# A change to a kernel

A Trainium2 kernel in raw Bass. Each change is traced through the code before it is run; then its result is given, and at the end why.

## The inputs

From the reference program:

~~~python
D_MODEL = 1024
BATCH = 1
SEQ = 256
DEPTH = 2
N_EVEN = (DEPTH + 1) // 2
N_ODD = DEPTH // 2
EPS = 1e-6
CONF_WIDTH = D_MODEL // 2
CONF_KERNEL = 31
LRU_WIDTH = D_MODEL // 2
LRU_HEADS = 8
LRU_HEAD_DIM = LRU_WIDTH // LRU_HEADS
LRU_CONV = 4
LRU_C = 8.0
AB_IN = 2 * CONF_WIDTH + 2 * LRU_WIDTH
AB_OUT = CONF_WIDTH + LRU_WIDTH
ML_HEADS = 8
ML_V_DIM = D_MODEL
ML_HEAD_V = ML_V_DIM // ML_HEADS
ML_HEAD_QK = ML_HEAD_V // 2
ML_QK_DIM = ML_HEADS * ML_HEAD_QK
ML_CHUNK = 64
ML_IN = 2 * ML_QK_DIM + 2 * ML_V_DIM + 2 * ML_HEADS
D_FF = int(math.ceil(8 * D_MODEL / 3 / 256)) * 256
GRID_W = 64
CTX_LEN = 256
N_Q_HEADS = 8
N_KV_HEADS = 2
GQA_GROUP = N_Q_HEADS // N_KV_HEADS
HEAD_DIM = 64
WINDOW = 128
ATT_BLOCK = 128
ROPE_BASE = 10000.0
Q_DIM = N_Q_HEADS * HEAD_DIM
KV_DIM = N_KV_HEADS * HEAD_DIM
SG_GROUPS = 8
SG_HEAD = 64
SG_WIDTH = SG_GROUPS * SG_HEAD
SG_CHUNK = 128
EVEN_IN = Q_DIM + 2 * KV_DIM + 2 * SG_WIDTH
EVEN_MIX = Q_DIM + SG_WIDTH
CONV_WIDTH = D_MODEL
def setup_inputs(seed=0):
    out = dict(first_inputs(seed))
    for name, value in second_inputs(seed + 1).items():
        if name != "x":
            out[name + "_2"] = value
    return out
def setup_inputs(seed=0):
    import zlib
    import numpy as np
    out = dict(_drawn_inputs(seed))
    spreads = {}
    factors = {'lru_b_a': 8.0,
     'lru_b_x': 8.0,
     'ctx_2': 6.314,
     'c_ctx_2': 2.826,
     'b_ada_2': 2.928,
     'g_norm2_2': 3.016,
     'attn_sink_2': 8.0,
     'g_sgu_2': 6.092,
     'b_spatial_2': 6.629,
     'b_router_group_2': 8.0,
     'b_router_expert_2': 8.0}
    for name, (base, spread) in spreads.items():
        noise = np.random.default_rng([zlib.crc32(name.encode()), seed]).standard_normal(out[name].shape)
        drawn = base * np.exp(spread * noise) if base else spread * noise
        out[name] = __import__('jax').numpy.asarray(drawn.astype(out[name].dtype))
    for name, factor in factors.items():
        out[name] = (out[name] * factor).astype(out[name].dtype)
    return out
~~~

## The kernel

This version passes the check below. Parts that the changes do not touch are left out, as marked.

~~~python
from contextlib import ExitStack
import concourse.bass as bass
from concourse import mybir
F32 = mybir.dt.float32
ALU = mybir.AluOpType
ACT = mybir.ActivationFunctionType
AX = mybir.AxisListType.X
P = 128
D = 1024
KT = D // P
T = 256
TT = T // P
DFF = 2816
FT = DFF // P
CH = 512
RING = 6
SLOT = KT * CH
# ... lines 18 to 23 left out
HEADS = 8
# ... lines 25 to 59 left out
class Turns:
    def __init__(self, engine):
        self.engine, self.given, self.taken = engine, {}, {}
    def give(self, instruction, sem):
        instruction.then_inc(sem, 1)
        self.given[sem] = self.given.get(sem, 0) + 1
    def take(self, sem, n=1):
        self.taken[sem] = self.taken.get(sem, 0) + n
        self.engine.wait_ge(sem, self.taken[sem])
    def own(self, sem, but=0):
        if self.given[sem] > but:
            self.engine.wait_ge(sem, self.given[sem] - but)
def build(nc, a, out):
    with ExitStack() as ctx:
# ... lines 74 to 77 left out
        ring = sb("ring", [P, RING, SLOT])
# ... lines 79 to 81 left out
        work = sb("work", [P, WORK])
# ... lines 83 to 85 left out
        ones = sb("ones", [P, P])
# ... lines 87 to 94 left out
        silu_c = sb("silu_c", [P, KT, 2])
        ada = sb("ada", [P, 2, 48, 2])
        scale_g = sb("scale_g", [P, 5, KT])
        rstd = sb("rstd", [P, T])
# ... lines 99 to 103 left out
        tmp = sb("tmp", [P, 2, T])
        crowd = ctx.enter_context(nc.sbuf_tensor("crowd", [P, 1], mybir.dt.int32))
        ps = ctx.enter_context(nc.psum_tensor("ps", [P, 8, 512], F32))
# ... lines 107 to 112 left out
        def region(at, *shape, n=P):
            size = 1
            for s in shape:
                size *= s
            assert at + size <= WORK
            w = work[0:n, at:at + size]
            if len(shape) == 2:
                return w.rearrange("p (a b) -> p a b", a=shape[0])
            return w
# ... lines 122 to 128 left out
        ones_row = ones[32:33, :]
# ... lines 130 to 135 left out
        den_a = region(6276, HTL, T)
        bx = region(7300, HTL, T)
# ... lines 138 to 143 stand in the diff
        k_m = region(1024, HTL, T)
        v_m = region(2048, TT, D)
# ... lines 146 to 148 left out
        dexp = region(8960, 2, 384)
        pm = region(9728, 2, 384)
# ... lines 151 to 166 left out
        pt = region(9728, 2, 2 * T)
# ... lines 168 to 198 left out
        slot_loaded = [sem(f"slot{s}_loaded") for s in range(RING)]
        tiles_act = sem("tiles_for_act")
        tiles_dve = sem("tiles_for_dve")
        memsets = sem("memsets_done")
        vchain = sem("vector_step_done")
        achain = sem("scalar_step_done")
# ... lines 205 to 211 stand in the diff
                 "k_ctx k_rope_read q_rope_read rotated scores_read maxima exps probs pt_ready att_out logits_read "
                 "router_max router_exp router_done router_gap router_gexp cgate cvalue bgate "
                 "htok_ready chosen_ready crowd_ready").split()
        S = {n: sem(n) for n in names}
# ... lines 216 to 218 left out
        chunks = []
        def chunk(src, nk=KT, cols=CH):
# ... lines 221 to 235 stand in the diff
                    chunk(a["w_ff_down"][l, c, :, k0:k0 + nk, :], nk=nk)
# ... lines 237 to 244 stand in the diff
        chunk(a["w_even_kv"], cols=256)
        for c in range(3):
            chunk(a["w_even"][c])
        for c in range(2):
            chunk(a["w_even_out"][c])
        moe_first = [len(chunks)]
        for n in range(3 * NEXP):
            chunk(None)
        for c in (2, 4, 3, 5, 0, 1):
            chunk(a["w_odd"][c])
        for c in range(2):
            chunk(a["w_odd_out"][c])
        moe_first.append(len(chunks))
# ... lines 258 to 263 stand in the diff
        block = ctx.enter_context(nc.Block())
        @block.tensor
        def _(pe):
# ... lines 267 to 272 stand in the diff
                if owner[b] is not None:
                    pe.wait_ge(*owner[b])
            def close_bank(b, last, full, free, reads=1):
                turn.give(last, full)
                bank_of[full].append(b)
                freed[free] = freed.get(free, 0) + reads
                owner[b] = (free, freed[free])
            def next_bank():
                state["bank"] = (state["bank"] + 1) % 4
                open_bank(state["bank"])
                return state["bank"]
            def stat_bank():
                state["stat"] ^= 1
                open_bank(4 + state["stat"])
                return 4 + state["stat"]
            def next_chunk():
                n = state["chunk"]
                state["chunk"] += 1
                pe.wait_ge(slot_loaded[n % RING], 16 * (n // RING + 1))
                _, nk, cols = chunks[n]
                return n, ring[:, n % RING, 0:nk * cols].rearrange("p (k c) -> p k c", k=nk)
            def release(n, full):
                released[n] = (full, turn.given[full])
            def product(w, m, rhs, full, free, ready=None, nready=KT):
# ... lines 297 to 303 left out
                close_bank(b, last, full, free)
                return b
            def dense(rhs, full, free, ready=None, nready=KT):
                n, w = next_chunk()
                for m in range(w.shape[2] // P):
                    product(w, m, rhs, full, free, ready, nready)
                    ready = None
                release(n, full)
            def stats(n=KT):
                b = stat_bank()
                for k in range(n):
# ... lines 315 to 329 stand in the diff
            close_bank(b, mm(ps[:, b, 0:HALF], ones_row, rowv("g_sgu"), start=True, stop=True),
                       tiles_act, S["rows_spread"])
            b = stat_bank()
            close_bank(b, mm(ps[:, b, 0:8], ones_row, rowv("sink"), start=True, stop=True),
                       tiles_act, S["rows_spread"])
            stats()
            dense(h, tiles_act, S["glu_gate"], S["h_ready"])
# ... lines 337 to 345 stand in the diff
                for g in range(2):
# ... lines 347 to 354 stand in the diff
                last = mm(ps[:, b, 0:T], ones[:], cv[:, j, :], start=(j == 0), stop=(j == HTL - 1))
            close_bank(b, last, tiles_dve, S["ln_mean"])
            stats(HTL)
            def project_norm(src, nready):
                dense(src, tiles_act, S["proj_copied"], S["mixed"], nready)
# ... lines 360 to 366 stand in the diff
                    ng, wg = next_chunk()
                    nu, wu = next_chunk()
                    for m in range(wg.shape[2] // P):
                        gate_bank.append(product(wg, m, h, tiles_act, S["ffn_gate_read"], ready))
                        ready = None
# ... lines 372 to 378 stand in the diff
                        n, w = next_chunk()
                        nk = w.shape[1]
                        for m in range(4):
                            for k in range(k0, k0 + nk):
                                if c == 0 and m == 0:
                                    turn.take(S["hidden"])
                                last = mm(ps[:, m, 0:T], w[:, k - k0, m * P:(m + 1) * P], ff[:, k, :],
                                          start=(k == 0), stop=(k == FT - 1))
                            if k0 + nk == FT:
                                close_bank(m, last, tiles_act, S["proj_copied"])
                        if k0 + nk < FT:
                            turn.give(last, down_part)
# ... lines 391 to 397 stand in the diff
            b = stat_bank()
            for t in range(TT):
# ... lines 400 to 403 left out
            close_bank(b, last, tiles_dve, S["gates_tok"])
            for c in range(2):
                dense(h, tiles_act, S["mo"])
            turn.take(S["gates_tok"])
            b = stat_bank()
# ... lines 409 to 412 left out
            close_bank(b, last, tiles_dve, S["gates_head"])
            for c in range(2):
                n, w = next_chunk()
                for t in range(TT):
                    b = next_bank()
                    for k in range(KT):
                        mm(ps[:, b, :], h[:, k, t * P:(t + 1) * P], w[:, k, :], start=(k == 0), stop=False)
# ... lines 420 to 427 stand in the diff
                last = nc.tensor.transpose(ps[:, b, 8 * t:8 * t + 8], ghead[:, 0, t * P:(t + 1) * P],
                                           ident[0:8, 0:8])
            close_bank(b, last, tiles_dve, S["acol_ready"])
            def head_scores(n):
                b = next_bank()
                close_bank(b, mm(ps[:, b, 0:T], sel8[:, n, :], ghead[:, 2, :], start=True, stop=True),
                           tiles_dve, S["exponents"])
                b = next_bank()
                lo = 64 * (n % 2)
                kk, qq = k_m[lo:lo + 64, n // 2, :], q_m[lo:lo + 64, n // 2, :]
                mm(ps[:, b, 0:T], kk[:, 0:P], qq, start=True, stop=True)
                close_bank(b, mm(ps[:, b, T:T + P], kk[:, P:T], qq[:, P:T], start=True, stop=True),
                           tiles_dve, S["weighted"])
            turn.take(S["gate_expm"])
            turn.take(S["mq"], 4)
# ... lines 443 to 453 stand in the diff
                close_bank(7, mm(ps[:, 7, P:T], ones[:], pm[:, n % 2, T:T + P], start=False, stop=True,
                                 skip_group_check=True), tiles_act, S["den_read"])
                open_bank(6)
                mm(ps[:, 6, 0:T], v_m[:, 0, n * P:(n + 1) * P], pm[:, n % 2, 0:T], start=True, stop=False,
                   skip_group_check=True)
                close_bank(6, mm(ps[:, 6, P:T], v_m[:, 1, n * P:(n + 1) * P], pm[:, n % 2, T:T + P],
                                 start=False, stop=True, skip_group_check=True), tiles_dve, S["head_out"])
            for n in range(HEADS):
                turn.take(S["squares"])
                b = stat_bank()
# ... lines 464 to 470 stand in the diff
            product(w, 0, hc, tiles_act, S["kraw_ready"], S["hc_ready"])
            product(w, 0, h, tiles_act, S["kraw_ready"], S["h_ready"])
            b = next_bank()
            for t in range(4):
                src = hc if t < 2 else h
                for k in range(KT):
                    last = mm(ps[:, b, t * P:(t + 1) * P], src[:, k, (t % 2) * P:(t % 2 + 1) * P],
                              w[:, k, P:2 * P], start=(k == 0), stop=(k == KT - 1))
            close_bank(b, last, tiles_act, S["vals"])
            release(n, tiles_act)
            dense(h, tiles_act, S["qraw_ready"])
# ... lines 482 to 499 left out
            for j in range(HTL):
                b = next_bank()
                close_bank(b, mm(ps[:, b, 0:T], perm[:, 0, :], q_a[:, j, :], start=True, stop=True),
                           tiles_dve, S["q_rope_read"])
            def att_scores(i):
                n, t = i // 2, i % 2
                lo = 64 * (n % 2)
                b = next_bank()
                close_bank(b, mm(ps[:, b, :], q_a[lo:lo + 64, n // 2, t * P:(t + 1) * P], kd[lo:lo + 64, n // 4, :],
                                 start=True, stop=True), tiles_dve, S["scores_read"])
# ... lines 510 to 525 stand in the diff
                    open_bank(b)
                lo = 64 * (n % 2)
                for k in range(4):
                    last = mm(ps[lo:lo + 64, b, t * P:(t + 1) * P], v_a[:, k, 64 * (n // 4):64 * (n // 4) + 64],
                              pt[:, i % 2, k * P:(k + 1) * P], start=(k == 0), stop=(k == 3))
                if i % 4 == 3:
                    close_bank(b, last, tiles_act, S["att_out"])
# ... lines 533 to 602 left out
            def all_tokens(e_, first):
                with pe.Fori(0, NEXP // 2) as i:
                    for e in range(2):
# ... lines 606 to 609 left out
                        mm(ps[:, 3, P:T], ones[:], dg[:, e, P:T], start=True, stop=True).then_inc(e_["row_full"], 1)
                        pe.wait_ge(slot_loaded[slots[0]], 16 * i + loads[0])
                        pe.wait_ge(slot_loaded[slots[1]], 16 * i + loads[1])
# ... lines 613 to 623 left out
                        pe.wait_ge(slot_loaded[slots[2]], 16 * i + loads[2])
# ... lines 625 to 641 left out
            def gathered_tokens(e_, first):
                gather(e_, 0)
                with pe.Fori(0, NEXP // 2) as i:
                    pe.wait_ge(e_["xg_ready"], 2 * i + 2)
                    for e in range(2):
                        slots, loads, (wg, wu, _) = matrices(first, e)
                        for j, w in enumerate((wg, wu)):
                            pe.wait_ge(slot_loaded[slots[j]], 16 * i + loads[j])
# ... lines 650 to 658 left out
                    for e in range(2):
                        slots, loads, (_, _, wd) = matrices(first, e)
                        pe.wait_ge(slot_loaded[slots[2]], 16 * i + loads[2])
# ... lines 662 to 682 left out
            ready = S["h_ready"]
            for free, full in (("cgate", tiles_act), ("cvalue", tiles_dve)) * 2 + (("bgate", tiles_act),) * 2:
                dense(h, full, S[free], ready)
                ready = None
# ... lines 687 to 691 left out
        def _(sp):
            for dst, src in ((vec[:], a["vec"]), (con[:], a["con"]), (misc[32:33, :], a["row"]), (misc[0:8, 0:SELS], a["sel"]), (gw[:], a["gate_w"]),
                             (rw[:], a["router_w"]), (wsp[:], a["w_sp"]), (bsp[:], a["b_sp"])):
                sp.dma_start(dst, src).then_inc(consts_loaded, 16)
            def load(n):
                if n >= RING:
                    sp.wait_ge(*released[n - RING])
                put(n)
            def put(n):
                src, nk, cols = chunks[n]
                sp.dma_start(ring[:, n % RING, 0:nk * cols].rearrange("p (k c) -> p k c", k=nk), src).then_inc(
                    slot_loaded[n % RING], 16)
            def load_experts(l):
# ... lines 705 to 707 left out
                for j, (w, e) in enumerate(order):
                    n = first + j
                    sp.wait_ge(*released[n - RING])
                    sp.dma_start(ring[:, n % RING, :], weights[w][l, e]).then_inc(slot_loaded[n % RING], 16)
                sp.wait_ge(S["crowd_ready"], l + 1)
                most = sp.value_load(crowd[0:1, 0:1])
                def rest(done):
                    with sp.Fori(0, NEXP // 2 - 1) as i:
                        for j, (w, e) in enumerate(order):
                            s_, per, at = done(w, e)
                            sp.wait_ge(s_, per * i + at)
                            slot = (first + j) % RING
                            sp.dma_start(ring[:, slot, :], weights[w][l, 2 * i + (2 + e)]).then_inc(
# ... lines 721 to 739 left out
        def _(pool):
            for dst, value in ((ones[:], 1.0), (bd[:], 0.0), (cpad[:, :, 0:CK - 1], 0.0), (rpad[:, :, 0:LK - 1], 0.0),
                               (eps[:], EPS), (zeros[:], 0.0)):
                nc.gpsimd.memset(dst, value).then_inc(memsets, 1)
        @block.scalar
        def _(act):
            turn = Turns(act)
            where = iter(bank_of[tiles_act])
            def A(out_, in_, f, bias=0.0, scale=1.0, **kw):
                return nc.scalar.activation(out_, in_, f, bias=bias, scale=scale, **kw)
            def tile():
                turn.take(tiles_act)
                return ps[:, next(where), :]
            def squares(src, ready=None, n=KT):
                for k in range(n):
                    if ready is not None:
                        turn.take(ready)
                    turn.give(A(sq[:, k, :], src[:, k, :], ACT.Square), S["squares"])
# ... lines 758 to 765 stand in the diff
                for half in range(2):
                    act.dma_start(bd[64 * half:64 * half + 64, g, :, 64 * half:64 * half + 64],
                                  a["lru_w"][g, half]).then_inc(blocks_loaded, 16)
            act.wait_ge(consts_loaded, 16 * 8)
            turn.give(A(silu_c[:], v("c").rearrange("p (a b) -> p a b", b=2), ACT.Sigmoid), S["c_sigmoid"])
            turn.give(A(sgu_g[:], tile()[:, 0:HALF], ACT.Copy), S["rows_spread"])
            turn.give(A(sink[:], tile()[:, 0:8], ACT.Copy), S["rows_spread"])
# ... lines 773 to 776 left out
            for j in range(HTL):
                turn.give(A(sgate[:, j, :], tile()[:, 0:T], ACT.Sigmoid, bias=b_in[:, 4 + j:5 + j]), S["glu_gate"])
            for j in range(HTL):
                turn.give(A(rpad[:, j, LK - 1:], tile()[:, 0:T], ACT.Identity, bias=b_in[:, 12 + j:13 + j]),
                          S["rec_in"])
# ... lines 782 to 789 stand in the diff
            turn.take(S["lam_abs"])
            turn.give(A(lamt[:, 4:8], lamt[:, 0:4], ACT.Exp, scale=-1.0), achain)
            turn.own(achain)
            turn.give(A(lamt[:, 8:12], lamt[:, 4:8], ACT.Ln, bias=1.0), S["lam_ln"])
            turn.take(S["lam_rate"])
            turn.own(S["lru_gate"])
            for j in range(HTL):
                last = A(th[:, j, :], th[:, j, :], ACT.Tanh, scale=lamt[:, 16 + j:17 + j])
# ... lines 798 to 824 stand in the diff
            for j in range(HTL):
                turn.give(A(q_m[:, j, :], tile()[:, 0:T], ACT.Identity, bias=mb[:, j:j + 1]), S["mq"])
            turn.take(S["kb_scaled"])
            for j in range(HTL):
                turn.give(A(k_m[:, j, :], tile()[:, 0:T], ACT.Identity, bias=lamt[:, 20 + j:21 + j], scale=0.125),
                          S["mk"])
            for j in range(KT):
                turn.give(A(so[:, j, :], tile()[:, 0:T], ACT.Sigmoid, bias=mb[:, 8 + j:9 + j]), S["mo"])
            turn.take(S["f_abs"])
            turn.give(A(ghead[:, 2, :], ghead[:, 2, :], ACT.Exp, scale=-1.0), achain)
            turn.own(achain)
            turn.give(A(ghead[:, 2, :], ghead[:, 2, :], ACT.Ln, bias=1.0), S["f_ln"])
# ... lines 837 to 860 stand in the diff
            squares(ctxr)
            norm_root(D, root_c)
            squares(x, S["x_ready"])
            norm_root(D)
            for s in range(2):
                turn.give(A(kraw[:, s, :], tile()[:, 0:T], ACT.Copy), S["kraw_ready"])
            turn.give(A(v_a[:], tile().rearrange("p (a b) -> p a b", a=4), ACT.Copy), S["vals"])
            for j in range(HTL):
                turn.give(A(q_a[:, j, :], tile()[:, 0:T], ACT.Copy), S["qraw_ready"])
# ... lines 870 to 873 left out
            for kv in range(2):
                turn.give(A(kd[:, kv, 0:T], tile()[:, 0:T], ACT.Copy), S["k_ctx"])
# ... lines 876 to 878 left out
            turn.own(S["z_sq"])
            turn.give(A(small[:, 6:8], small[:, 4:6], ACT.Sqrt, bias=eps[:], scale=1.0 / HALF), S["z_root"])
            def att_exp(i):
                turn.take(S["maxima"])
                turn.give(A(pexp[:, i % 2, :], sm[:, i % 2, :], ACT.Exp, bias=small[:, 10 + i % 2:11 + i % 2],
                            accum_out=small[:, 12 + i % 2:13 + i % 2]), achain)
# ... lines 885 to 895 stand in the diff
                squares(x, S["x_added"])
                norm_root(D)
            latent_norm()
            def experts(l):
                e_ = E[l]
                for t in range(TT):
                    turn.take(S["router_max"])
                    turn.give(A(rt[:, 5, 0:4], lg[:, t, 0:4], ACT.Exp, bias=small[:, 20:21],
# ... lines 904 to 911 left out
                with act.If(most > CAP):
                    with act.Fori(0, NEXP // 2) as i:
                        for e in range(2):
                            act.wait_ge(e_["row_full"], 2 * i + e + 1)
                            A(gb[:, e, :], ps[:, 3, 0:T], ACT.Copy).then_inc(e_["row_copied"], 1)
# ... lines 917 to 919 left out
                with act.Else():
                    def slots_in(pair):
                        for b in range(2):
                            act.wait_ge(e_["gathered"], 2 * pair + b + 1)
                            A(xg[:, 4 * b:4 * b + 4, :], ps[:, 2 + b, :].rearrange("p (a b) -> p a b", a=4),
                              ACT.Copy).then_inc(e_["xg_ready"], 1)
                    slots_in(0)
                    with act.Fori(0, NEXP // 2) as i:
# ... lines 928 to 931 left out
                        for b in range(2):
                            act.wait_ge(e_["turned"], 2 * i + b + 1)
                            A(yt[:, b * 512:(b + 1) * 512], ps[:, 2 + b, :], ACT.Copy).then_inc(e_["yt_ready"], 1)
# ... lines 935 to 946 left out
        def _(dve):
# ... lines 948 to 951 left out
            def step(instruction, signal=vchain):
                turn.give(instruction, signal)
                turn.own(signal)
            def tile():
                turn.take(tiles_dve)
                return ps[:, next(where), :]
            def stt(out_, in0, scalar, in1, op0, op1):
                return V.scalar_tensor_tensor(out=out_, in0=in0, scalar=scalar, in1=in1, op0=op0, op1=op1)
            def inverse_root(src=root):
                turn.take(S["roots"])
                step(V.reciprocal(rstd[:], src[:]))
# ... lines 963 to 974 stand in the diff
            dve.wait_ge(consts_loaded, 16 * 8)
            step(stt(lamt[:, 0:4], v("lam"), -1.0, v("lam"), ALU.mult, ALU.max), S["lam_abs"])
            step(V.tensor_scalar(lamt[:, 20:24], v("ml_b")[:, 4:8], 0.125, None, ALU.mult), S["kb_scaled"])
            turn.take(S["c_sigmoid"])
            step(V.tensor_tensor(silu_c[:], silu_c[:], v("c").rearrange("p (a b) -> p a b", b=2), ALU.mult),
                 S["silu_c"])
# ... lines 981 to 1005 left out
            step(V.tensor_scalar(lamt[:, 16:20], lamt[:, 12:16], LRU_C / 2, None, ALU.mult), S["lam_rate"])
# ... lines 1007 to 1017 left out
            for j in range(HTL):
                turn.give(V.tensor_tensor_scan(den_a[:, j, :], th[:, j, :], bx[:, j, :], 0.0, ALU.mult, ALU.add),
                          vchain)
            turn.own(vchain)
            turn.take(S["gelu_in"], HTL)
            step(V.tensor_tensor(ymix[:, HTL:KT, :], den_a[:], gin[:], ALU.mult))
            step(V.tensor_scalar(tmp[:, 0, :], tile()[:, 0:T], 1.0 / HALF, None, ALU.mult), S["ln_mean"])
            for j in range(HTL):
                step(V.tensor_tensor(cv[:, j, :], cv[:, j, :], tmp[:, 0, :], ALU.subtract), S["ln_centred"])
            inverse_root()
            for j in range(HTL):
                step(stt(cv[:, j, :], cv[:, j, :], v("ln_g")[:, j:j + 1], rstd[:], ALU.mult, ALU.mult))
                step(V.tensor_scalar(cv[:, j, :], cv[:, j, :], v("ln_b")[:, j:j + 1], None, ALU.add), S["ln_normed"])
# ... lines 1031 to 1036 stand in the diff
                for m in range(FT):
                    turn.take(S["ffn_sig"])
# ... lines 1039 to 1044 stand in the diff
            step(V.tensor_copy(gtok[:], tile()[:, 0:32].rearrange("p (a b) -> p a b", a=TT)), S["gates_tok"])
            step(V.tensor_copy(ghead[:, 0:2, :], tile()[0:8].rearrange("p (a b) -> p a b", a=2)), S["gates_head"])
            step(stt(ghead[:, 2, :], ghead[:, 1, :], -1.0, ghead[:, 1, :], ALU.mult, ALU.max), S["f_abs"])
            turn.take(S["f_ln"])
            step(stt(ghead[:, 1, :], ghead[:, 1, :], 0.0, ghead[:, 2, :], ALU.min, ALU.subtract))
            step(V.tensor_tensor_scan(ghead[:, 3, :], ghead[:, 1, :], zeros[0:8, 0:T], 0.0, ALU.add, ALU.add))
            step(V.tensor_tensor(ghead[:, 0, :], ghead[:, 0, :], ghead[:, 3, :], ALU.subtract), S["gate_a"])
            step(V.tensor_tensor_scan(ghead[:, 2, :], ghead[:, 0, :], ghead[:, 0, :], 0.0, ALU.max, ALU.max))
            step(V.tensor_tensor(ghead[:, 3, :], ghead[:, 3, :], ghead[:, 2, :], ALU.add), S["gate_m"])
            step(V.tensor_copy(acol[:], tile()[:, 0:16].rearrange("p (a b) -> p a b", a=TT)), S["acol_ready"])
            def exponents(n):
                big = tile()
                step(stt(darg[:, n % 2, 0:T], big[:, 0:T], acol[:, 0, n:n + 1], tri, ALU.subtract, ALU.max))
# ... lines 1058 to 1070 stand in the diff
                step(V.tensor_tensor(y_m[:, n, :], tile()[:, 0:T], tmp[:, 1, :], ALU.mult), S["head_out"])
            turn.take(S["mo"], KT)
            for n in range(HEADS):
                turn.take(S["head_roots"])
                step(V.reciprocal(sq[:, n, :], sq[:, n, :]))
# ... lines 1076 to 1094 stand in the diff
                src = tile()
                step(V.tensor_tensor(rope_t[:, 0, :], src[:, 0:T], cos, ALU.mult))
                step(V.tensor_tensor(rope_t[:, 1, :], src[:, T:2 * T], sin, ALU.mult), S["k_rope_read"])
                step(V.tensor_tensor(kd[:, kv, T:2 * T], rope_t[:, 0, :], rope_t[:, 1, :], ALU.add))
            turn.take(S["qraw_ready"], HTL)
            for j in range(HTL):
                step(V.tensor_tensor(rope_t[:, 1, :], tile()[:, 0:T], sin, ALU.mult), S["q_rope_read"])
                step(V.tensor_tensor(rope_t[:, 0, :], q_a[:, j, :], cos, ALU.mult))
                step(V.tensor_tensor(q_a[:, j, :], rope_t[:, 0, :], rope_t[:, 1, :], ALU.add),
                     S["rotated"] if j == HTL - 1 else vchain)
# ... lines 1105 to 1114 left out
            for t in range(TT):
                step(stt(z_a[:, t, :], zc[:, t, :], small[:, 8 + t:9 + t], sgu_g[:], ALU.mult, ALU.mult),
                     S["z_normed"] if t == TT - 1 else vchain)
            def att_max(i):
                n, t, c = i // 2, i % 2, i % 2
                step(stt(sm[:, c, :], tile(), 0.125, window[:, t, :], ALU.mult, ALU.add), S["scores_read"])
# ... lines 1121 to 1130 stand in the diff
                                     ALU.add))
# ... lines 1132 to 1137 stand in the diff
            def add_to_x(src, k, l, part):
                step(stt(x[:, k, :], src, ada[:, l, 8 * part + k, 0:1], x[:, k, :], ALU.mult, ALU.add), S["x_added"])
            def one_hot(dst, values, top, n):
                step(V.tensor_scalar(rt[:, 0, 0:n], values, top, None, ALU.is_equal))
                step(V.tensor_tensor_scan(rt[:, 1, 0:n], rt[:, 0, 0:n], zeros[:, 0:n], 0.0, ALU.add, ALU.add))
                step(stt(dst, rt[:, 1, 0:n], 1.0, rt[:, 0, 0:n], ALU.is_equal, ALU.mult))
# ... lines 1144 to 1266 left out
        def _(sp):
            sp.wait_ge(S["h_ready"], h_count[0])
# ... lines 1269 to 1336 left out
    arrays["w_ada"] = np.stack([tiled(w) for w in g["w_ada_2"]])
# ... lines 1338 to 1384 left out
~~~

## The check

Each version is built for the chip and then run in the instruction-level simulator with its race detector on. The run must end, and the outputs must be finite and agree with the reference within bounds. A version can fail by a data race, a semaphore race, a deadlock, NaN or inf, wrong values, a read of memory that it has not written, or a refusal by the build. The simulator fills memory that was never written with NaN and refuses most reads of bytes that still belong to an earlier tile.

## Change 1, to the kernel above

~~~diff
--- before.py
+++ after.py
@@ -138,6 +138,7 @@
         cv = region(8324, HTL, T)
         ymix = region(9348, KT, T)
         ff = region(0, FT, T)
+        made = region(FT * T + 4 * T, 2, 2 * 512).rearrange("p a (w c) -> p a w c", w=2)
         sgt = region(FT * T, 2, T)
         fft = region(FT * T + 2 * T, 2, T)
         q_m = region(0, HTL, T)
@@ -205,7 +206,7 @@
         down_part = sem("down_part_done")
         out_stored = sem("out_stored")
         names = ("rows_spread c_sigmoid silu_c ada_raw squares roots x_ready x_added h_ready hc_ready glu_gate glu "
-                 "rec_in gelu_in lru_conv lru_gate lam_abs lam_ln lam_rate lru_tanh lru_root conf_conv ln_mean "
+                 "rec_in gelu_in lru_conv ada_made lru_gate lam_abs lam_ln lam_rate lru_tanh lru_root conf_conv ln_mean "
                  "ln_centred ln_normed ln_sigmoid mixed proj_copied ffn_sig ffn_gate_read hidden kb_scaled mq mk mo mv "
                  "gates_tok gates_head f_abs f_ln gate_a gate_m gate_expm acol_ready exponents decays weighted absden "
                  "den_read head_out head_roots kraw_ready vals qraw_ready u_gelu z_gelu z_centred z_sq z_root z_normed "
@@ -221,15 +222,17 @@
             chunks.append((src, nk, cols))
         for c in (1, 0, 3, 2):
             chunk(a["ab_w_in"][c])
-        for c in range(12):
-            chunk(a["w_ada"][0, c])
         for c in range(2):
             chunk(a["ab_w_out"][c])
+        ada_chunks = []
         def ffn_chunks(l):
             for c in range(6):
                 n = min(CH, DFF - c * CH)
                 chunk(a["w_ff_gate"][l, c, :, :, 0:n], cols=n)
                 chunk(a["w_ff_up"][l, c, :, :, 0:n], cols=n)
+                for i in range(2):
+                    ada_chunks.append(len(chunks))
+                    chunk(a["w_ada"][l, 2 * c + i])
             for c in range(2):
                 for k0 in range(0, FT, KT):
                     nk = min(KT, FT - k0)
@@ -237,8 +240,6 @@
         ffn_chunks(0)
         for c in (0, 1, 4, 5, 2, 3):
             chunk(a["ml_w_in"][c])
-        for c in range(12):
-            chunk(a["w_ada"][1, c])
         for c in range(2):
             chunk(a["ml_w_out"][c])
         ffn_chunks(1)
@@ -258,6 +259,8 @@
         for n in range(3 * NEXP):
             chunk(None)
         released = {}
+        def conditions(l, c):
+            return 2 if l == 0 and c < 4 else 1
         bank_of = {tiles_act: [], tiles_dve: []}
         h_count = []
         gate_bank = []
@@ -267,6 +270,7 @@
             turn = Turns(pe)
             freed = {}
             owner = [None] * 8
+            made_so_far = [0]
             state = {"chunk": 0, "bank": 0, "stat": 0}
             mm = nc.tensor.matmul
             def open_bank(b):
@@ -315,15 +319,14 @@
                     turn.take(S["squares"])
                     last = mm(ps[:, b, 0:T], ones[:], sq[:, k, :], start=(k == 0), stop=(k == n - 1))
                 close_bank(b, last, tiles_act, S["roots"])
-            def ada_chunk():
-                n, w = next_chunk()
-                b = stat_bank()
-                for m in range(4):
-                    for k in range(KT):
-                        last = mm(ps[:, b, 2 * m:2 * m + 2], w[:, k, m * P:(m + 1) * P], silu_c[:, k, :],
-                                  start=(k == 0), stop=(k == KT - 1))
-                close_bank(b, last, tiles_act, S["ada_raw"])
-                release(n, tiles_act)
+            def ada_sums(l, c):
+                for w in range(conditions(l, c)):
+                    turn.take(S["ada_made"])
+                    b = stat_bank()
+                    for m in range(4):
+                        last = mm(ps[:, b, 2 * m:2 * m + 2], made[:, c % 2, w, m * P:(m + 1) * P], ones[:, 0:2],
+                                  start=True, stop=True)
+                    close_bank(b, last, tiles_act, S["ada_raw"])
             pe.wait_ge(consts_loaded, 16 * 8)
             pe.wait_ge(memsets, 6)
             b = stat_bank()
@@ -337,9 +340,6 @@
             dense(h, tiles_dve, S["glu"])
             dense(h, tiles_act, S["rec_in"])
             dense(h, tiles_act, S["gelu_in"])
-            turn.take(S["silu_c"])
-            for c in range(2):
-                ada_chunk()
             pe.wait_ge(blocks_loaded, 64)
             for j in range(HTL):
                 turn.take(S["lru_conv"])
@@ -347,8 +347,6 @@
                     b = next_bank()
                     close_bank(b, mm(ps[:, b, 0:T], bd[:, g, j, :], xr[:, j, :], start=True, stop=True),
                                tiles_act, S["lru_gate"])
-            for c in range(10):
-                ada_chunk()
             b = stat_bank()
             for j in range(HTL):
                 turn.take(S["conf_conv"])
@@ -360,7 +358,7 @@
                 dense(src, tiles_act, S["proj_copied"])
                 stats()
             project_norm(ymix, HTL)
-            def ffn():
+            def ffn(l):
                 stats()
                 ready = S["h_ready"]
                 for c in range(6):
@@ -372,7 +370,17 @@
                         product(wu, m, h, tiles_dve, S["hidden"])
                     release(ng, tiles_dve)
                     release(nu, tiles_dve)
+                    for i in range(2):
+                        made_so_far[0] += conditions(l, 2 * c + i)
+                        released[state["chunk"]] = (S["ada_made"], made_so_far[0])
+                        state["chunk"] += 1
+                    if c:
+                        ada_sums(l, 2 * c - 2)
+                        ada_sums(l, 2 * c - 1)
                 for c in range(2):
+                    if c:
+                        ada_sums(l, 10)
+                        ada_sums(l, 11)
                     for b in range(4):
                         open_bank(b)
                     for k0 in range(0, FT, KT):
@@ -391,7 +399,7 @@
                         release(n, down_part if k0 + nk < FT else tiles_act)
                 state["bank"] = 3
                 stats()
-            ffn()
+            ffn(0)
             stats()
             dense(h, tiles_act, S["mq"], S["h_ready"])
             dense(h, tiles_act, S["mk"])
@@ -420,8 +428,6 @@
                     last = mm(ps[:, b, :], ones_row, rowv("v_b")[:, c * CH:(c + 1) * CH], start=False, stop=True)
                     close_bank(b, last, tiles_act, S["mv"])
                 release(n, tiles_act)
-            for c in range(4):
-                ada_chunk()
             turn.take(S["gate_a"])
             b = stat_bank()
             for t in range(TT):
@@ -443,11 +449,11 @@
             turn.take(S["mk"], 4)
             turn.take(S["mv"], 4)
             head_scores(0)
+            head_scores(1)
             for n in range(HEADS):
-                if n + 1 < HEADS:
-                    head_scores(n + 1)
-                ada_chunk()
                 turn.take(S["weighted"])
+                if n + 2 < HEADS:
+                    head_scores(n + 2)
                 open_bank(7)
                 mm(ps[:, 7, T:2 * T], sel8[:, n, :], ghead[:, 3, :], start=True, stop=True)
                 mm(ps[:, 7, 0:T], ones[:], pm[:, n % 2, 0:T], start=True, stop=False, skip_group_check=True)
@@ -464,7 +470,7 @@
                 close_bank(b, mm(ps[:, b, 0:T], ones[:], sq[:, n, :], start=True, stop=True),
                            tiles_act, S["head_roots"])
             project_norm(y_m, KT)
-            ffn()
+            ffn(1)
             stats()
             stats()
             n, w = next_chunk()
@@ -510,16 +516,21 @@
             turn.take(S["k_ctx"], 2)
             turn.take(S["vals"])
             turn.take(S["rotated"])
-            att_scores(0)
-            for i in range(2 * HEADS):
-                if i + 1 < 2 * HEADS:
-                    att_scores(i + 1)
-                n, t = i // 2, i % 2
+            def att_turn(i):
                 turn.take(S["probs"])
                 b = stat_bank()
                 for k in range(4):
                     last = nc.tensor.transpose(ps[:, b, k * P:(k + 1) * P], pexp[:, i % 2, k * P:(k + 1) * P], ident)
                 close_bank(b, last, tiles_act, S["pt_ready"])
+            att_scores(0)
+            att_scores(1)
+            att_turn(0)
+            for i in range(2 * HEADS):
+                if i + 2 < 2 * HEADS:
+                    att_scores(i + 2)
+                if i + 1 < 2 * HEADS:
+                    att_turn(i + 1)
+                n, t = i // 2, i % 2
                 turn.take(S["pt_ready"])
                 b = 6 + (n // 2) % 2
                 if i % 4 == 0:
@@ -758,8 +769,9 @@
             def norm_root(count, to=root):
                 turn.give(A(to[:], tile()[:, 0:T], ACT.Sqrt, bias=eps[:], scale=1.0 / count), S["roots"])
             def ada_out(l, c):
-                turn.give(A(ada[:, l, 4 * c:4 * c + 4, :], tile()[:, 0:8].rearrange("p (a b) -> p a b", a=4),
-                            ACT.Copy), S["ada_raw"])
+                for w in range(conditions(l, c)):
+                    turn.give(A(ada[:, l, 4 * c:4 * c + 4, w], tile()[:, 0:8].rearrange("p (a b) -> p a b", b=2)[:, :, 0],
+                                ACT.Copy), S["ada_raw"])
             act.dma_start(x[:], a["x"]).then_inc(x_loaded, 16)
             act.wait_ge(memsets, 6)
             for g in range(2):
@@ -782,8 +794,6 @@
             for j in range(HTL):
                 turn.give(A(gin[:, j, :], tile()[:, 0:T], ACT.Gelu_apprx_tanh, bias=b_in[:, 8 + j:9 + j]),
                           S["gelu_in"])
-            for c in range(2):
-                ada_out(0, c)
             for j in range(HTL):
                 turn.give(A(th[:, j, :], tile()[:, 0:T], ACT.Sigmoid, bias=v("b_a")[:, j:j + 1]), S["lru_gate"])
                 turn.give(A(bx[:, j, :], tile()[:, 0:T], ACT.Sigmoid, bias=v("b_x")[:, j:j + 1]), S["lru_gate"])
@@ -798,27 +808,31 @@
                 turn.give(last, S["lru_tanh"])
             turn.own(S["lru_tanh"])
             turn.give(A(den_a[:], th[:], ACT.Sqrt), S["lru_root"])
-            for c in range(2, 12):
-                ada_out(0, c)
             squares(cv, S["ln_centred"], HTL)
             norm_root(HALF)
             for j in range(HTL):
                 turn.take(S["ln_normed"])
                 turn.give(A(sgate[:, j, :], cv[:, j, :], ACT.Sigmoid), S["ln_sigmoid"])
-            def project_norm():
+            def project_norm(l=None):
                 for m in range(KT):
+                    if m == KT // 2 and l is not None:
+                        ada_out(l, 10)
+                        ada_out(l, 11)
                     turn.give(A(h[:, m, :], tile()[:, 0:T], ACT.Copy), S["proj_copied"])
                     turn.own(S["proj_copied"])
                     turn.give(A(sq[:, m, :], h[:, m, :], ACT.Square), S["squares"])
                 norm_root(D)
-            def ffn():
+            def ffn(l):
                 squares(x, S["x_ready"])
                 norm_root(D)
                 for m in range(FT):
                     turn.give(A(sgt[:, m % 2, :], tile()[:, 0:T], ACT.Sigmoid), S["ffn_sig"])
-                project_norm()
+                    if (m % 4 == 3 or m == FT - 1) and m > 3:
+                        ada_out(l, 2 * (m // 4) - 2)
+                        ada_out(l, 2 * (m // 4) - 1)
+                project_norm(l)
             project_norm()
-            ffn()
+            ffn(0)
             squares(x, S["x_ready"])
             norm_root(D)
             mb = v("ml_b")
@@ -837,24 +851,22 @@
             for c in range(2):
                 for t in range(TT):
                     turn.give(A(v_m[:, t, c * CH:(c + 1) * CH], tile(), ACT.Copy), S["mv"])
-            for c in range(4):
-                ada_out(1, c)
             turn.take(S["gate_m"])
             turn.give(A(ghead[:, 3, :], ghead[:, 3, :], ACT.Exp, scale=-1.0), S["gate_expm"])
             def decay(n):
                 turn.take(S["exponents"])
                 turn.give(A(dexp[:, n % 2, :], darg[:, n % 2, :], ACT.Exp, scale=-1.0), S["decays"])
             decay(0)
+            decay(1)
             for n in range(HEADS):
-                if n + 1 < HEADS:
-                    decay(n + 1)
-                ada_out(1, 4 + n)
+                if n + 2 < HEADS:
+                    decay(n + 2)
                 turn.give(A(absd[:, n % 2, :], tile()[:, 0:T], ACT.Abs), S["absden"])
             squares(y_m, S["head_out"])
             for n in range(HEADS):
                 turn.give(A(sq[:, n, :], tile()[:, 0:T], ACT.Sqrt, bias=eps[:], scale=1.0 / P), S["head_roots"])
             project_norm()
-            ffn()
+            ffn(1)
             turn.own(S["roots"])
             act.dma_start(ctxr[:], a["ctx"]).then_inc(ctx_loaded, 16)
             act.wait_ge(ctx_loaded, 16)
@@ -885,11 +897,16 @@
                 turn.own(achain)
                 turn.give(A(small[:, 14 + i % 2:15 + i % 2], sink[:, i // 2:i // 2 + 1], ACT.Exp,
                             bias=small[:, 10 + i % 2:11 + i % 2]), S["exps"])
+            def att_turned(i):
+                turn.give(A(pt[:, i % 2, :], tile(), ACT.Copy), S["pt_ready"])
             att_exp(0)
+            att_exp(1)
+            att_turned(0)
             for i in range(2 * HEADS):
+                if i + 2 < 2 * HEADS:
+                    att_exp(i + 2)
                 if i + 1 < 2 * HEADS:
-                    att_exp(i + 1)
-                turn.give(A(pt[:, i % 2, :], tile(), ACT.Copy), S["pt_ready"])
+                    att_turned(i + 1)
                 if i % 4 == 3:
                     turn.give(A(mix[:, i // 4, :], tile()[:, 0:T], ACT.Copy), S["att_out"])
             def latent_norm():
@@ -963,12 +980,17 @@
             def pre_norm(g):
                 inverse_root()
                 for k in range(KT):
-                    step(stt(h[:, k, :], x[:, k, :], g[:, k:k + 1], rstd[:], ALU.mult, ALU.mult), S["h_ready"])
+                    turn.give(stt(h[:, k, :], x[:, k, :], g[:, k:k + 1], rstd[:], ALU.mult, ALU.mult), S["h_ready"])
             def post_norm(g):
                 inverse_root()
-                for k in range(KT):
-                    step(stt(tmp[:, k % 2, :], h[:, k, :], g[:, k:k + 1], rstd[:], ALU.mult, ALU.mult))
-                    step(V.tensor_tensor(x[:, k, :], x[:, k, :], tmp[:, k % 2, :], ALU.add), S["x_ready"])
+                for k in range(KT + 1):
+                    if k < KT:
+                        turn.give(stt(h[:, k, :], h[:, k, :], g[:, k:k + 1], rstd[:], ALU.mult, ALU.mult), vchain)
+                    if k:
+                        turn.own(vchain, k < KT)
+                        turn.give(V.tensor_tensor(x[:, k - 1, :], x[:, k - 1, :], h[:, k - 1, :], ALU.add),
+                                  S["x_ready"])
+                turn.own(S["x_ready"])
             def gain(name, l):
                 return v(name)[:, 8 * l:8 * l + 8]
             dve.wait_ge(memsets, 6)
@@ -1031,6 +1053,22 @@
             for j in range(HTL):
                 turn.take(S["ln_sigmoid"])
                 step(V.tensor_tensor(ymix[:, j, :], cv[:, j, :], sgate[:, j, :], ALU.mult), S["mixed"])
+            def ada_make(l, c):
+                n = ada_chunks[12 * l + c]
+                slot = ring[:, n % RING, :].rearrange("p (k c) -> p k c", k=KT)
+                if 12 * l + c >= 2:
+                    turn.take(S["ada_raw"], conditions(l, c - 2) if c >= 2 else 1)
+                dve.wait_ge(slot_loaded[n % RING], 16 * (n // RING + 1))
+                ws = range(conditions(l, c))
+                for k in range(KT):
+                    for w in ws:
+                        to, by = made[:, c % 2, w, :], silu_c[:, k, w:w + 1]
+                        if k:
+                            turn.own(vchain, len(ws) - 1 - (w if k == KT - 1 else 0))
+                            last = stt(to, slot[:, k, :], by, to, ALU.mult, ALU.add)
+                        else:
+                            last = V.tensor_scalar(to, slot[:, k, :], by, None, ALU.mult)
+                        turn.give(last, S["ada_made"] if k == KT - 1 else vchain)
             def ffn(l):
                 post_norm(gain("post_mix_g", l))
                 pre_norm(gain("pre_ffn_g", l))
@@ -1039,6 +1077,9 @@
                     step(V.tensor_tensor(fft[:, m % 2, :], ps[:, next(gates), 0:T], sgt[:, m % 2, :], ALU.mult),
                          S["ffn_gate_read"])
                     step(V.tensor_tensor(ff[:, m, :], tile()[:, 0:T], fft[:, m % 2, :], ALU.mult), S["hidden"])
+                    if m % 4 == 3 or m == FT - 1:
+                        ada_make(l, 2 * (m // 4))
+                        ada_make(l, 2 * (m // 4) + 1)
                 post_norm(gain("post_ffn_g", l))
             ffn(0)
             pre_norm(gain("pre_mix_g", 1))
@@ -1058,13 +1099,13 @@
                 step(stt(darg[:, n % 2, T:T + P], big[:, P:T], acol[:, 1, n:n + 1], tri[:, 0:P],
                          ALU.subtract, ALU.max), S["exponents"])
                 return tile()
-            following = exponents(0)
+            scores = [exponents(0), exponents(1)]
             for n in range(HEADS):
-                scores = following
-                if n + 1 < HEADS:
-                    following = exponents(n + 1)
                 turn.take(S["decays"])
-                step(V.tensor_tensor(pm[:, n % 2, :], scores[:, 0:384], dexp[:, n % 2, :], ALU.mult), S["weighted"])
+                step(V.tensor_tensor(pm[:, n % 2, :], scores[n][:, 0:384], dexp[:, n % 2, :], ALU.mult),
+                     S["weighted"])
+                if n + 2 < HEADS:
+                    scores.append(exponents(n + 2))
                 turn.take(S["absden"])
                 step(V.tensor_tensor(tmp[:, 0, :], ps[:, 7, T:2 * T], absd[:, n % 2, :], ALU.max), S["den_read"])
                 step(V.reciprocal(tmp[:, 1, :], tmp[:, 0, :]))
@@ -1076,19 +1117,24 @@
                 step(stt(y_m[:, n, :], y_m[:, n, :], v("head_g")[:, n:n + 1], sq[:, n, :], ALU.mult, ALU.mult))
                 step(V.tensor_tensor(y_m[:, n, :], y_m[:, n, :], so[:, n, :], ALU.mult), S["mixed"])
             ffn(1)
-            turn.take(S["ada_raw"], 24)
+            turn.take(S["ada_raw"], 2)
             bias = v("b_ada").rearrange("p (l m) -> p l m", l=2)
-            for w in range(2):
-                step(V.tensor_tensor(ada[:, :, :, w], ada[:, :, :, w], bias, ALU.add))
+            step(V.tensor_tensor(ada[:, :, :, 0], ada[:, :, :, 0], bias, ALU.add))
+            step(V.tensor_tensor(ada[:, 0, 0:16, 1], ada[:, 0, 0:16, 1], bias[:, 0, 0:16], ALU.add))
             for i, (l, part, w, g) in enumerate(((0, 1, 0, "g_norm1"), (0, 1, 1, "g_norm1"), (0, 4, 0, "g_norm2"),
                                                  (1, 1, 0, "g_norm1"), (1, 4, 0, "g_norm2"))):
                 step(stt(scale_g[:, i, :], ada[:, l, 8 * part:8 * part + 8, w], 1.0, gain(g, l), ALU.add, ALU.mult))
             def modulated_norm(dst, src, which, l, part, w, ready, from_root=root):
                 inverse_root(from_root)
-                for k in range(KT):
-                    step(stt(tmp[:, k % 2, :], src[:, k, :], scale_g[:, which, k:k + 1], rstd[:], ALU.mult, ALU.mult))
-                    step(V.tensor_scalar(dst[:, k, :], tmp[:, k % 2, :], ada[:, l, 8 * part + k, w:w + 1], None,
-                                         ALU.add), ready)
+                for k in range(KT + 1):
+                    if k < KT:
+                        turn.give(stt(dst[:, k, :], src[:, k, :], scale_g[:, which, k:k + 1], rstd[:],
+                                      ALU.mult, ALU.mult), vchain)
+                    if k:
+                        turn.own(vchain, k < KT)
+                        turn.give(V.tensor_scalar(dst[:, k - 1, :], dst[:, k - 1, :],
+                                                  ada[:, l, 8 * part + k - 1, w:w + 1], None, ALU.add), ready)
+                turn.own(ready)
             modulated_norm(hc, ctxr, 1, 0, 0, 1, S["hc_ready"], root_c)
             modulated_norm(h, x, 0, 0, 0, 0, S["h_ready"])
             for kv in range(2):
@@ -1121,10 +1167,7 @@
                 step(V.tensor_reduce(small[:, 16 + c:17 + c], sm[:, c, :], AX, ALU.max))
                 step(V.tensor_scalar(small[:, 10 + c:11 + c], small[:, 16 + c:17 + c], sink[:, n:n + 1], -1.0,
                                      ALU.max, ALU.mult), S["maxima"])
-            att_max(0)
-            for i in range(2 * HEADS):
-                if i + 1 < 2 * HEADS:
-                    att_max(i + 1)
+            def att_probs(i):
                 c = i % 2
                 turn.take(S["exps"])
                 step(V.tensor_tensor(small[:, 18 + c:19 + c], small[:, 12 + c:13 + c], small[:, 14 + c:15 + c],
@@ -1132,6 +1175,14 @@
                 step(V.reciprocal(small[:, 18 + c:19 + c], small[:, 18 + c:19 + c]))
                 step(V.tensor_scalar(pexp[:, c, :], pexp[:, c, :], small[:, 18 + c:19 + c], None, ALU.mult),
                      S["probs"])
+            att_max(0)
+            att_max(1)
+            att_probs(0)
+            for i in range(2 * HEADS):
+                if i + 2 < 2 * HEADS:
+                    att_max(i + 2)
+                if i + 1 < 2 * HEADS:
+                    att_probs(i + 1)
             turn.take(S["u_gelu"], HTL)
             for j in range(HTL):
                 step(V.tensor_tensor(mix[:, HTL + j, :], tile()[:, 0:T], u_a[:, j, :], ALU.mult), S["mixed"])
~~~

### Trace

1. Inventory, in diff order.
 - `made` at `region(FT*T + 4*T, 2, 1024)`; semaphore `ada_made`.
 - The `w_ada` chunks move among the ffn chunks; `conditions(l, c)`.
 - PE: `ada_sums` replaces `ada_chunk` (stat banks 4/5); `ffn(l)`; `head_scores` and `att_scores`/`att_turn` run further ahead.
 - ACT: `ada_out` per condition, moved; `decay`, `att_exp`, `att_turned` reordered.
 - DVE: `pre_norm`, `post_norm`, `modulated_norm` overlap in place; `ada_make`; bias add split; attention and decay loops reordered.

2. Space of `made`. FT*T = 5632, `sgt` 5632–6144, `fft` 6144–6656, `made` 6656–8704. It meets `den_a` 6276–7300, `bx` 7300–8324 and `cv` 8324–9348, and ends before `ymix` at 9348. `ymix` to 11396 already fits WORK. Does `ffn(0)` overwrite live data? The DVE read `den_a` and `bx` in owned steps. ACT's last `cv` reads signal `ln_sigmoid`, which the DVE takes. PE's `cv` reads precede the `ln_mean` tile. Closed.

3. `made` against the mLSTM buffers placed above 4096, some on left-out lines. PE's last reads for layer 0 are `ada_sums(0, 11)`, ahead of the second down product. ACT leaves `project_norm` only after that product's tiles, and the DVE takes roots afterwards, so both later writers follow those reads. In layer 1, `ada_make` runs after `post_norm` took roots, hence after PE consumed `y_m`. Closed.

4. Chunk numbers. `ab_w_in` 0–3, `ab_w_out` 4–5, `ffn(0)` pairs 6–29 (ada 8, 9, 12, 13, … 28, 29), down 30–35, `ml_w_in` 36–41, `ml_w_out` 42–43, `ffn(1)` 44–73. The total still has 24 ada chunks, so later slots are unchanged. PE skips two numbers per c with `state["chunk"] += 1`, matching the list. For c = 0, `released[8]` = (`ada_made`, 2) and `released[9]` = (`ada_made`, 4). The DVE reads slot 8 % 6 = 2 after waiting 16 * 2, and chunk 14 reuses it only after both conditions signalled.

5. Deadlock around the ring? Chunk 8 needs only `released[2]`. Chunk 14 (gate, c = 2) needs `ada_make(0, 0)`, run by the DVE after m = 3. At m = 7 the DVE waits `ada_raw` for c = 0: PE issues `ada_sums(0, 0)` after the m = 7 products, and ACT runs `ada_out` after the m = 7 sigmoid. Both sit upstream of that wait. At the end, chunk 34 needs `released[28]` from m = 21, whose `ada_raw` wait is for chunk 8 of the layer, summed at the end of c = 5. No cycle.

6. Tile order for ACT. PE closes gates 4–7, then sums 0 (two) and 1 (two); ACT does sigmoids 4–7, then `2 * (7 // 4) - 2` = 0 and 1. Middle, m = 15: PE c = 3 gives 4, 5; ACT 2 * 3 - 2 = 4, 5. Last, m = 21: PE c = 5 gives 8, 9; ACT 2 * 5 - 2 = 8, 9. Chunks 10, 11 lie between down halves on PE, and at m == 4 in `project_norm(l)` on ACT. They agree.

7. Counts of `ada_raw`. Layer 0 gives 4 * 2 + 8 = 16, layer 1 gives 12, total 28. DVE takes: layer 0 c = 2..11 makes 14; layer 1 c = 0, 1 adds 2; c = 2..11 adds 10, making 26; the last take adds 2, making 28. Each take covers the previous user of `made[:, c % 2]`. PE takes `ada_made` once per condition, in the order the DVE gives.

8. `ada_make` read-after-write. The Trainium skill (the VectorE page) says same-engine order alone does not make such a read safe. Two conditions: with `vchain` at G after k = 0, k = 1 w = 0 waits G-1, which is its own w = 0 write; w = 1 then waits G+1-1 = G. At k = 7, w = 0 waits X-1, and its give goes to `ada_made`; w = 1 uses but = 0 and waits X. One condition waits for everything. All hazards are covered.

9. Values of the sums. `made` holds the per-partition sum over k; the matmul with `ones[:, 0:2]` sums partitions, giving two equal columns at 2m, 2m+1. Each has `start=True` with nothing accumulating; the Trainium skill (the PSUM page) says such a start clears bits, not data, so the four m groups survive. ACT picks column 0 of [P, 4, 2] into `ada[:, l, 4c:4c+4, w]`, four against four. Condition 1 exists for chunks 0–3 of layer 0, entries 0–15. Its printed readers are `scale_g` part 1 (8–15) and the `hc` shift part 0 (0–7). The bias add covers exactly 0:16, so nothing unwritten is read in the printed lines.

10. Norms. `post_norm`, k = 1: stt 1 given, `own(vchain, 1)` waits stt 0, then the add reads `h[:, 0]`. At k = 8, but = 0. `own(x_ready)` closes before `pre_norm` writes `h` or reads `x`. Can `pre_norm` without own leave a reader of `rstd` behind the next reciprocal? That reciprocal follows roots computed from PE work which took every `h_ready`. Ordered. `modulated_norm` follows the same pattern and owns `ready` at the end, so the second call's `rstd` write is safe.

11. mLSTM loop. Heads 0 and 1 fill four ordinary banks. At n, PE takes `weighted` n before `head_scores(n + 2)`, which reuses banks freed by `exponents` n and `weighted` n. DVE tile order: two for n + 2, then bank 6; PE closes alike. `darg[:, n % 2]` is rewritten after `decays` n; `dexp` slot n % 2 after `exponents` n + 2, which the DVE gives after `weighted` n. For n = 6, 7 neither side issues more. `pm` is rewritten after `head_out` of n - 2. Closed.

12. Attention. ACT `att_exp(i + 2)` overwrites `pexp[:, i % 2]`: it follows `att_turned(i)`, so PE's transposes and `att_probs(i)` are done. `sm` and `small[10 + c]` are rewritten after `exps` i. `pt` slot (i + 1) % 2 is written after transposes i + 1, which follow the mix matmuls of i - 1 on PE; the Trainium skill (the TensorE page) states matmuls complete in program order. ACT tiles run turned(i + 1), then `att_out` at i % 4 == 3, as PE closes them. `att_probs(i + 1)` needs only `att_exp(i + 1)`, issued one trip earlier. Last trip i = 15 issues neither. No cycle.

13. Legality and removals. The `made` operands are SBUF, fp32, 128 partitions; [P, 1] scalars are legal on the VectorE. The removed PE take of `silu_c` loses its only printed purpose, since the DVE owns that step.

14. Weighing: no fault follows from the printed lines. The riskiest new access is the DVE overwrite of `made[:, c % 2]` while PE may still sum it, closed by `turn.take(S["ada_raw"], conditions(l, c - 2) if c >= 2 else 1)`. The forecast is a pass, with doubt left for the omitted lines.

Verdict before the run: it passes the check (chance of passing: 87 in 100).

### Result

The version passed the check.

## Why change 1 passed

A near version failed with a data race:

~~~text
RaceCondition: Single-core race (core 0)
READ(work) without proper synchronization with prior op WRITE(work) which is DVE instruction #244, but this READ is only synchronized with DVE instructions through #243.
[cut]
~~~

From that version to this one:

~~~diff
--- before.py
+++ after.py
@@ -1065,5 +1065,5 @@
                         to, by = made[:, c % 2, w, :], silu_c[:, k, w:w + 1]
                         if k:
-                            turn.own(vchain, len(ws) - 1)
+                            turn.own(vchain, len(ws) - 1 - (w if k == KT - 1 else 0))
                             last = stt(to, slot[:, k, :], by, to, ALU.mult, ALU.add)
                         else:
@@ -1118,5 +1118,5 @@
                 step(V.tensor_tensor(y_m[:, n, :], y_m[:, n, :], so[:, n, :], ALU.mult), S["mixed"])
             ffn(1)
-            turn.take(S["ada_raw"], 6)
+            turn.take(S["ada_raw"], 2)
             bias = v("b_ada").rearrange("p (l m) -> p l m", l=2)
             step(V.tensor_tensor(ada[:, :, :, 0], ada[:, :, :, 0], bias, ALU.add))
~~~

The riskiest place is the accumulation in `ada_make`, which reads and rewrites `made` on one engine with a relaxed wait. For two conditions, steps up to k = 6 all give `vchain`, so leaving one increment unwaited still covers the write of the same w. At k = 7 the w = 0 step gives `ada_made` instead. `vchain` then stays at X, whose last increment belongs to k = 6, w = 1, the very bytes that k = 7, w = 1 reads. `len(ws) - 1 - (w if k == KT - 1 else 0)` makes that wait X.

The near version kept `turn.own(vchain, len(ws) - 1)`, so it waited X - 1. Its message fits: a read of `work` synchronized through DVE #243 while the write is #244, the k = 6, w = 1 write, since this wait is the only one that the repair strengthens.

The rule is in the message (a read must be synchronized with the write before it) and in the Trainium skill's VectorE page, which says the DRAIN does not make a same-engine read-after-write safe. That page also measures that one intervening DVE op removes the stale read. Here k = 7, w = 0 intervenes, so harm on a chip from this race is not shown. The other differing line is a separate repair: taking 6 would ask for 26 + 6 = 32 `ada_raw` signals where only 28 are given, a wait that could not be met, and the message does not speak of it.

The trace in hindsight. The forecast was right. Step 8 decided it: it found that at k = 7 the w = 0 step gives `ada_made`, so w = 1 must wait X. Recounts agree: `ada_raw` 16 + 12 = 28, taken as 14 + 2 + 10 + 2; `made` 6656–8704; ada chunks 8, 9 to 28, 29. Step 3 rested partly on left-out buffer placements and step 14 on omitted lines; for the checker, the pass settles both doubts.

To carry over. When a same-engine wait leaves out the last n increments of a semaphore, recount it at every trip where one of the interleaved writers signals another semaphore, because the allowance then reaches the reader's own producer.
